# A change to a kernel

A Trainium2 kernel in Tile. Each change is traced through the code before it is run; then its result is given, and at the end why.

## The inputs

From the reference program:

~~~python
D_MODEL = 1024
BATCH = 1
SEQ = 2048
DEPTH = 1
D_MIX = D_MODEL
HEAD_DIM = 64
N_Q_HEADS = 8
N_KV_HEADS = 2
Q_PER_KV = N_Q_HEADS // N_KV_HEADS
D_ATTN = N_Q_HEADS * HEAD_DIM
D_CONV = D_MIX - D_ATTN
CONV_WIDTH = 31
WINDOW = 128
BLOCK = 128
N_BUCKETS = 32
MAX_EXACT = N_BUCKETS // 2
MAX_DISTANCE = 128
D_FF = int(math.ceil(8 * D_MODEL / 3 / 256) * 256)
EPS = 1e-6
D_Q = N_Q_HEADS * HEAD_DIM
D_KV = N_KV_HEADS * HEAD_DIM
D_IN = D_Q + 2 * D_KV + 2 * D_CONV
kernel_name = "hymba_conformer_swa_sink_hybrid"
_drawn_inputs = setup_inputs
def setup_inputs(seed: int = 0) -> dict:
    key = jax.random.key(seed)
    ks = jax.random.split(key, 20)
    f = jnp.float32
    nrm = lambda k, shp, sc: jax.random.normal(k, shp, f) * sc
    gain = lambda k, n: 1.0 + 0.05 * jax.random.normal(k, (n,), f)
    return {
        "x": jax.random.normal(ks[0], (BATCH, SEQ, D_MODEL), f),
        "mix_pre_g": gain(ks[1], D_MODEL),
        "mix_post_g": gain(ks[2], D_MODEL),
        "ffn_pre_g": gain(ks[3], D_MODEL),
        "ffn_post_g": gain(ks[4], D_MODEL),
        "w_in": nrm(ks[5], (D_MODEL, D_IN), D_MODEL ** -0.5),
        "conv_dw": nrm(ks[6], (CONV_WIDTH, D_CONV), CONV_WIDTH ** -0.5),
        "conv_dw_b": nrm(ks[7], (D_CONV,), 0.02),
        "conv_ln_g": gain(ks[8], D_CONV),
        "conv_ln_b": nrm(ks[9], (D_CONV,), 0.02),
        "w_conv_pw": nrm(ks[10], (D_CONV, D_CONV), D_CONV ** -0.5),
        "attn_sinks": nrm(ks[11], (N_Q_HEADS,), 0.5),
        "rel_bias": nrm(ks[12], (N_BUCKETS, N_Q_HEADS), 0.5),
        "w_out": nrm(ks[13], (D_MIX, D_MODEL), D_MIX ** -0.5),
        "w_gate": nrm(ks[14], (D_MODEL, D_FF), D_MODEL ** -0.5),
        "w_up": nrm(ks[15], (D_MODEL, D_FF), D_MODEL ** -0.5),
        "w_down": nrm(ks[16], (D_FF, D_MODEL), D_FF ** -0.5),
    }
def setup_inputs(seed=0):
    import zlib
    import numpy as np
    out = dict(_drawn_inputs(seed))
    spreads = {}
    factors = {'conv_ln_b': 3.676, 'attn_sinks': 8.0}
    for name, (base, spread) in spreads.items():
        noise = np.random.default_rng([zlib.crc32(name.encode()), seed]).standard_normal(out[name].shape)
        drawn = base * np.exp(spread * noise) if base else spread * noise
        out[name] = __import__('jax').numpy.asarray(drawn.astype(out[name].dtype))
    for name, factor in factors.items():
        out[name] = (out[name] * factor).astype(out[name].dtype)
    return out
~~~

## The kernel

This version passes the check below.

~~~python
import math
from contextlib import ExitStack
import numpy as np
import concourse.bacc as bacc
import concourse.bass as bass
import concourse.tile as tile
from concourse import bass_utils, mybir
from concourse._compat import with_exitstack
from concourse.masks import make_identity
F32 = mybir.dt.float32
F32R = mybir.dt.float32r
BF16 = mybir.dt.bfloat16
I32 = mybir.dt.int32
AF = mybir.ActivationFunctionType
ALU = mybir.AluOpType
PSUM = bass.MemoryType.PSUM
DRAM = bass.MemoryType.DRAM
S = 2048
D = 1024
DFF = 2816
P = 128
T = 512
NT = S // T
KC = D // P
NF = DFF // P
TAPS = 31
HALO = TAPS - 1
EPS = 1e-6
NEG = -1e30
W3 = 3 * P
@with_exitstack
def layer_kernel(ctx, tc, x, cols, rows, sinks, relb, onehot, exch, w_in, w_pw, w_out, w_gate, w_up, w_down, out):
    nc = tc.nc
    ctx.enter_context(nc.allow_non_contiguous_dma(reason="broadcast and skewed constant loads"))
    cst = ctx.enter_context(tc.tile_pool(name="cst", bufs=1))
    sb = ctx.enter_context(tc.tile_pool(name="sb", bufs=1))
    ps = ctx.enter_context(tc.tile_pool(name="ps", bufs=1, space=PSUM))
    dr = ctx.enter_context(tc.tile_pool(name="dr", bufs=1, space=DRAM))
    uid = [0]
    lab = ["X0"]
    def nm(s):
        uid[0] += 1
        return f"{s}@{lab[0]}_{uid[0]}"
    def f4(shape=(P, D), dt=F32):
        return sb.tile(list(shape), dt, tag="f4", name=nm("f4"), bufs=10)
    def hl():
        return sb.tile([P, 2, T], F32R, tag="hl", name=nm("hl"), bufs=16)
    def mid(shape=(P, 2, T), dt=F32R):
        return sb.tile(list(shape), dt, tag="mid", name=nm("mid"), bufs=6)
    def f2(shape=(P, T), dt=F32):
        return sb.tile(list(shape), dt, tag="f2", name=nm("f2"), bufs=8)
    def sm(n, dt=F32):
        return sb.tile([P, n], dt, tag="sm", name=nm("sm"), bufs=24)
    def bank(tag, bufs):
        return ps.tile([P, T], F32, tag=tag, name=nm(tag), bufs=bufs)
    mm = lambda: bank("mm", 3)
    tr = lambda: bank("tr", 4)
    cv = lambda: bank("cv", 1)
    act = nc.scalar.activation
    stt = nc.vector.scalar_tensor_tensor
    vtt = nc.vector.tensor_tensor
    vts = nc.vector.tensor_scalar
    ptt = nc.gpsimd.tensor_tensor
    mat = nc.tensor.matmul
    def weight(src):
        raw = sb.tile([P, D], F32, tag="raw", name=nm("raw"), bufs=3)
        nc.sync.dma_start(raw, src)
        w = sb.tile([P, 2, D], F32R, tag="w", name=nm("w"), bufs=4)
        act(w[:, 0], raw, AF.Copy)
        ptt(w[:, 1], raw, w[:, 0].bitcast(F32), ALU.subtract)
        return w
    def rsqrt(ssq, n, mean_over):
        v = sm(n)
        y = sm(n)
        t = sm(n)
        vts(v, ssq, 1.0 / mean_over, EPS, ALU.mult, ALU.add)
        vts(y.bitcast(I32), v.bitcast(I32), 1, None, ALU.logical_shift_right)
        vts(y.bitcast(I32), y.bitcast(I32), -1, 0x5F3759DF, ALU.mult, ALU.add)
        for _ in range(3):
            vtt(t, y, y, ALU.mult)
            stt(t, v, -0.5, t, ALU.mult, ALU.mult)
            stt(y, t, 1.5, y, ALU.add, ALU.mult)
        return y
    def three(o, pairs):
        n = 3 * len(pairs)
        i = 0
        for (sh, sl), (mh, ml) in pairs:
            for a, b in ((sh, mh), (sh, ml), (sl, mh)):
                mat(o, a, b, start=i == 0, stop=i == n - 1)
                i += 1
    ident = cst.tile([P, P], F32, name="ident")
    make_identity(nc, ident)
    NCOL = cols.shape[1]
    colt = cst.tile([P, NCOL], F32, name="colt")
    nc.sync.dma_start(colt, cols)
    g_pre = colt[:, 0:8]
    g_ffn = colt[:, 8:16]
    dwb = colt[:, 16:20]
    ln_g = colt[:, 20:24]
    ln_b = colt[:, 24:28]
    dw = colt[:, 28 : 28 + 4 * TAPS].rearrange("p (c j) -> p c j", c=4)
    half = cst.tile([P, 4 * TAPS + 8], F32, name="half")
    dwh = half[:, : 4 * TAPS].rearrange("p (c j) -> p c j", c=4)
    vts(dwh, dw, 0.5, None, ALU.mult)
    lnh = half[:, 4 * TAPS :]
    vts(lnh, colt[:, 20:28], 0.5, None, ALU.mult)
    snk = cst.tile([P, 8], F32, name="snk")
    nc.sync.dma_start(snk, sinks.partition_broadcast(P))
    nsnk = cst.tile([P, 8], F32, name="nsnk")
    vts(nsnk, snk, -1.0, None, ALU.mult)
    mixT = dr.tile([KC, P, S], F32, name="mixT")
    h_scr = dr.tile([S, D], F32, name="h_scr")
    flip = f2((P, P))
    nc.sync.dma_start(flip, exch)
    rel = cst.tile([33, 8], F32, name="rel")
    nc.vector.memset(rel, 1.0)
    nc.sync.dma_start(rel[0:32], relb)
    oh = f2((P, W3))
    nc.sync.dma_start(oh[0:33], onehot)
    pb = tr()
    mat(pb[0:8, 0:W3], rel, oh[0:33], start=True, stop=True)
    bs = f2((P, W3))
    nc.vector.tensor_copy(bs[0:8], pb[0:8, 0:W3])
    b_scr = dr.tile([8, W3], F32, name="b_scr")
    nc.sync.dma_start(b_scr, bs[0:8])
    bias = []
    for g in range(2):
        t = mid((P, 4, 256), F32)
        rev = f4()
        src = b_scr[4 * g : 4 * g + 4]
        nc.sync.dma_start(
            rev.rearrange("p (h k) -> p h k", h=4),
            bass.AP(tensor=src.tensor, offset=src.offset, ap=[[1, P], [W3, 4], [1, 256]]),
        )
        for n in range(2):
            o = tr()
            mat(o, flip, rev[:, n * T : (n + 1) * T], start=True, stop=True)
            nc.vector.tensor_copy(t.rearrange("p h k -> p (h k)")[:, n * T : (n + 1) * T], o)
        bias.append(t)
    kz = []
    for g in range(2):
        o = 64 * (1 - g)
        row = []
        for _ in range(2):
            k = mid((P, T + P), F32R)
            nc.gpsimd.memset(k[o : o + 64].bitcast(F32), 0.0)
            nc.gpsimd.memset(k[64 * g : 64 * g + 64, 0:P].bitcast(F32), 0.0)
            row.append(k)
        kz.append(row)
    vtok = cst.tile([P, 5, P], F32, name="vtok")
    glu_scr = dr.tile([4, P, S], F32, name="glu_scr")
    hn_scr = dr.tile([S, D], F32, name="hn_scr")
    qs = {}
    def transpose_split(xs, g):
        hn = []
        for k in range(KC):
            b = tr()
            for s in range(4):
                nc.tensor.transpose(b[:, s * P : (s + 1) * P], xs(s, k), ident)
            hk = hl()
            act(hk[:, 0], b, AF.Copy, scale=g[:, k : k + 1])
            stt(hk[:, 1], b, g[:, k : k + 1], hk[:, 0].bitcast(F32), ALU.mult, ALU.subtract)
            hn.append(hk)
        return hn
    def stage_a(t, before_kv):
        L = f"A{t}"
        lab[0] = L
        xs = []
        ssq = sm(4)
        for s in range(4):
            xt = f4()
            r0 = t * T + s * P
            nc.sync.dma_start(xt, x[r0 : r0 + P])
            j = f2((P, D), BF16)
            act(j, xt, AF.Square, accum_out=ssq[:, s : s + 1])
            xs.append(xt)
        r = rsqrt(ssq, 4, D)
        for s in range(4):
            act(xs[s], xs[s], AF.Copy, scale=r[:, s : s + 1])
        hn = transpose_split(lambda s, k: xs[s][:, k * P : (k + 1) * P], g_pre)
        yield 3.5
        lab[0] = L
        def proj(u):
            w = weight(w_in[u]).rearrange("p a (k c) -> p a k c", c=P)
            o = mm()
            three(o, [((w[:, 0, k], w[:, 1, k]), (hn[k][:, 0], hn[k][:, 1])) for k in range(KC)])
            return o
        for c in range(4):
            og = proj(2 * c)
            th = f2()
            act(th, og, AF.Tanh, scale=0.5)
            yield 5.2
            lab[0] = L
            oa = proj(2 * c + 1)
            g = f2()
            stt(g, th, 1.0, oa, ALU.add, ALU.mult)
            nc.sync.dma_start(glu_scr[c, :, t * T : (t + 1) * T], g)
            yield 5.2
            lab[0] = L
        before_kv()
        lab[0] = L
        ok = proj(8)
        for g in range(2):
            sl = slice(64 * g, 64 * g + 64)
            kh, kl = kz[g]
            if t:
                act(kh[sl, 0:P], kh[sl, T : T + P].bitcast(F32), AF.Copy)
                act(kl[sl, 0:P], kl[sl, T : T + P].bitcast(F32), AF.Copy)
            act(kh[sl, P:], ok[sl], AF.Copy)
            vtt(kl[sl, P:], ok[sl], kh[sl, P:].bitcast(F32), ALU.subtract)
        yield 5.2
        lab[0] = L
        ov = proj(9)
        vt = f2()
        act(vt, ov, AF.Copy)
        pv = tr()
        for s in range(4):
            nc.tensor.transpose(pv[:, s * P : (s + 1) * P], vt[:, s * P : (s + 1) * P], ident)
        if t:
            nc.vector.tensor_copy(vtok[:, 0], vtok[:, 4])
        nc.vector.tensor_copy(vtok[:, 1:5].rearrange("p a b -> p (a b)"), pv)
        yield 5.6
        lab[0] = L
        q = []
        for i in range(4):
            oq = proj(10 + i)
            qi = hl()
            act(qi[:, 0], oq, AF.Copy, scale=0.125)
            stt(qi[:, 1], oq, 0.125, qi[:, 0].bitcast(F32), ALU.mult, ALU.subtract)
            q.append(qi)
            yield 5.2
            lab[0] = L
        qs[t] = q
    def stage_b(t):
        L = f"B{t}"
        q = qs[t]
        for b in range(4):
            lab[0] = L
            first = t == 0 and b == 0
            lo = P if first else 0
            tok = slice(b * P, (b + 1) * P)
            win = slice(b * P, b * P + 256)
            mx = sm(8)
            pr = [f4((P, 4, 256)) for _ in range(2)]
            for i in range(4):
                o = tr().rearrange("p (g k) -> p g k", g=2)
                for g in range(2):
                    kh, kl = kz[g]
                    three(o[:, g], [((q[i][:, 0, tok], q[i][:, 1, tok]), (kh[:, win], kl[:, win]))])
                for g in range(2):
                    nc.vector.tensor_tensor_reduce(
                        out=pr[g][:, i, lo:],
                        in0=o[:, g, lo:],
                        in1=bias[g][:, i, lo:],
                        op0=ALU.add,
                        op1=ALU.max,
                        scale=1.0,
                        scalar=NEG,
                        accum_out=mx[:, 4 * g + i : 4 * g + i + 1],
                    )
                yield 0.65
                lab[0] = L
            negm = sm(8)
            stt(negm, mx, -1.0, nsnk, ALU.mult, ALU.min)
            es = sm(8)
            vtt(es, negm, snk, ALU.add)
            act(es, es, AF.Exp)
            den = sm(8)
            for g in range(2):
                for i in range(4):
                    h = 4 * g + i
                    act(
                        pr[g][:, i, lo:],
                        pr[g][:, i, lo:],
                        AF.Exp,
                        bias=negm[:, h : h + 1],
                        accum_out=den[:, h : h + 1],
                    )
            vtt(den, den, es, ALU.add)
            rd = sm(8)
            nc.vector.reciprocal(rd, den)
            yield 0.65
            pt = []
            for g in range(2):
                lab[0] = L
                ptt(
                    pr[g][:, :, lo:],
                    pr[g][:, :, lo:],
                    rd[:, 4 * g : 4 * g + 4].unsqueeze(2).to_broadcast([P, 4, 256 - lo]),
                    ALU.mult,
                )
                pg = f4((P, 2, T))
                for kb in range(1 if first else 0, 2):
                    o = tr()
                    for i in range(4):
                        nc.tensor.transpose(o[:, i * P : (i + 1) * P], pr[g][:, i, kb * P : (kb + 1) * P], ident)
                    act(pg[:, kb], o, AF.Copy)
                pt.append(pg)
                yield 0.9
            lab[0] = L
            o = tr()
            for kb in range(1 if first else 0, 2):
                for g in range(2):
                    sl = slice(64 * g, 64 * g + 64)
                    mat(o[sl], vtok[:, b + kb, sl], pt[g][:, kb], start=first or kb == 0, stop=kb == 1)
            at = f2()
            act(at, o, AF.Copy)
            c0 = t * T + b * P
            nc.sync.dma_start(
                mixT[0:4, :, c0 : c0 + P].rearrange("c p t -> p c t"), at.rearrange("p (c t) -> p c t", c=4)
            )
            yield 1.8
    def stage_c(t):
        L = f"C{t}"
        yt = sb.tile([P, 4, 4 * P], F32, tag="yt", name=f"yt@{L}", bufs=1)
        for c in range(4):
            lab[0] = L
            g = sb.tile([P, HALO + T], F32, tag="glu", name=nm("glu"), bufs=2)
            if t == 0:
                nc.vector.memset(g[:, 0:HALO], 0.0)
                nc.sync.dma_start(g[:, HALO:], glu_scr[c, :, 0:T])
            else:
                nc.sync.dma_start(g, glu_scr[c, :, t * T - HALO : (t + 1) * T])
            y = cv()
            vts(y, g[:, 0:T], dwh[:, c, 0:1], dwb[:, c : c + 1], ALU.mult, ALU.add)
            for j in range(1, TAPS):
                stt(y, g[:, j : j + T], dwh[:, c, j : j + 1], y, ALU.mult, ALU.add)
                yield 0.68
                lab[0] = L
            yc = f2()
            act(yc, y, AF.Copy)
            yield 0.68
            lab[0] = L
            b = tr()
            for s in range(4):
                nc.tensor.transpose(b[:, s * P : (s + 1) * P], yc[:, s * P : (s + 1) * P], ident)
            act(yt[:, :, c * P : (c + 1) * P], b.rearrange("p (s c) -> p s c", c=P), AF.Copy)
            yield 0.1
        lab[0] = L
        mv = sm(8).rearrange("p (s a) -> p s a", a=2)
        for s in range(4):
            st = sm(6)
            nc.vector.bn_stats(st, yt[:, s])
            nc.vector.bn_aggr(mv[:, s], st)
        r = rsqrt(mv[:, :, 1], 4, 1.0)
        nmr = sm(4)
        stt(nmr, mv[:, :, 0], -1.0, r, ALU.mult, ALU.mult)
        yield 4
        lab[0] = L
        for s in range(4):
            act(yt[:, s], yt[:, s], AF.Identity, scale=r[:, s : s + 1], bias=nmr[:, s : s + 1])
        sc = []
        for c in range(4):
            b = tr()
            for s in range(4):
                nc.tensor.transpose(b[:, s * P : (s + 1) * P], yt[:, s, c * P : (c + 1) * P], ident)
            th = f2()
            act(th, b, AF.Tanh, scale=lnh[:, c : c + 1], bias=lnh[:, 4 + c : 5 + c])
            v = f2()
            act(v, b, AF.Identity, scale=ln_g[:, c : c + 1], bias=ln_b[:, c : c + 1])
            stt(v, th, 1.0, v, ALU.add, ALU.mult)
            h = hl()
            act(h[:, 0], v, AF.Copy)
            ptt(h[:, 1], v, h[:, 0].bitcast(F32), ALU.subtract)
            sc.append(h)
            yield 2
            lab[0] = L
        for mp in range(2):
            w = weight(w_pw[mp]).rearrange("p a (m k c) -> p a m k c", m=2, c=P)
            for m in range(2):
                o = mm()
                three(o, [((w[:, 0, m, k], w[:, 1, m, k]), (sc[k][:, 0], sc[k][:, 1])) for k in range(4)])
                z = f2()
                act(z, o, AF.Copy, scale=0.5)
                nc.sync.dma_start(mixT[4 + 2 * mp + m, :, t * T : (t + 1) * T], z)
                yield 2
                lab[0] = L
    def ss(s):
        return slice((s % 4) * P, (s % 4 + 1) * P)
    def block_matmul(acc, units, ng, L):
        for s in range(len(acc)):
            for n in range(2):
                lab[0] = L
                o = tr()
                cs = slice(n * T, (n + 1) * T)
                three(o, [((a[s // 4][:, 0, ss(s)], a[s // 4][:, 1, ss(s)]), (w[:, 0, cs], w[:, 1, cs])) for a, w in units])
                if ng == 0:
                    nc.vector.tensor_copy(acc[s][:, cs], o)
                else:
                    vtt(acc[s][:, cs], acc[s][:, cs], o, ALU.add)
                yield 0.65 * len(units)
    def post_scale(acc, g_row):
        n = len(acc)
        ssq = sm(n)
        for s in range(n):
            j = f2((P, D), BF16)
            act(j, acc[s], AF.Square, accum_out=ssq[:, s : s + 1])
        r = rsqrt(ssq, n, D)
        gb = f4()
        nc.sync.dma_start(gb, rows[g_row].partition_broadcast(P))
        for s in range(n):
            stt(acc[s], acc[s], r[:, s : s + 1], gb, ALU.mult, ALU.mult)
    def stage_w(w, spill, G):
        L = f"W{w}"
        lab[0] = L
        acc = [f4() for _ in range(4)]
        for gi in range(KC // G):
            units = []
            for c in range(G * gi, G * gi + G):
                lab[0] = L
                m = f2()
                nc.sync.dma_start(m, mixT[c, :, w * T : (w + 1) * T])
                a = hl()
                act(a[:, 0], m, AF.Copy)
                vtt(a[:, 1], m, a[:, 0].bitcast(F32), ALU.subtract)
                units.append(([a], weight(w_out[c])))
            yield from block_matmul(acc, units, gi, L)
        lab[0] = L
        post_scale(acc, 0)
        ssq = sm(4)
        hs = []
        for s in range(4):
            xt = f4()
            r0 = w * T + s * P
            nc.sync.dma_start(xt, x[r0 : r0 + P])
            ptt(acc[s], xt, acc[s], ALU.add)
            nc.sync.dma_start(h_scr[r0 : r0 + P], acc[s])
            j = f2((P, D), BF16)
            act(j, acc[s], AF.Square, accum_out=ssq[:, s : s + 1])
        r = rsqrt(ssq, 4, D)
        for s in range(4):
            act(acc[s], acc[s], AF.Copy, scale=r[:, s : s + 1])
            if spill:
                r0 = w * T + s * P
                nc.sync.dma_start(hn_scr[r0 : r0 + P], acc[s])
        yield 0.1
        hns[w] = acc
    def load_hn(w):
        lab[0] = f"W{w}"
        parts = {}
        def get(s, k):
            n = k // 4
            if (s, n) not in parts:
                parts[s, n] = xt = f2()
                r0 = w * T + s * P
                nc.sync.dma_start(xt, hn_scr[r0 : r0 + P, n * T : (n + 1) * T])
            return parts[s, n][:, (k % 4) * P : (k % 4 + 1) * P]
        return get
    hns = {}
    def stage_f(ws, make_hn, finish=None):
        L = f"F{ws[0]}"
        lab[0] = L
        nsub = 4 * len(ws)
        acc = []
        hn_t = []
        mids = {}
        def gate_up(f):
            lab[0] = L
            wg = weight(w_gate[f]).rearrange("p a (k c) -> p a k c", c=P)
            wu = weight(w_up[f]).rearrange("p a (k c) -> p a k c", c=P)
            sgs = []
            for hi in range(len(ws)):
                if len(hn_t) <= hi:
                    hn_t.append(make_hn[hi]())
                lab[0] = L
                hn = hn_t[hi]
                o = mm()
                three(o, [((wg[:, 0, k], wg[:, 1, k]), (hn[k][:, 0], hn[k][:, 1])) for k in range(KC)])
                sg = f2()
                act(sg, o, AF.Silu)
                sgs.append(sg)
                yield 5.2
            ms = []
            for hn, sg in zip(hn_t, sgs):
                lab[0] = L
                o = mm()
                three(o, [((wu[:, 0, k], wu[:, 1, k]), (hn[k][:, 0], hn[k][:, 1])) for k in range(KC)])
                vtt(sg, sg, o, ALU.mult)
                m = mid()
                act(m[:, 0], sg, AF.Copy)
                ptt(m[:, 1], sg, m[:, 0].bitcast(F32), ALU.subtract)
                ms.append(m)
                yield 5.2
            mids[f] = ms
        for f in range(NF + 1):
            if f < NF:
                yield from gate_up(f)
            elif finish:
                finish()
            if f % 2 == 0 and f:
                lab[0] = L
                wd = [weight(w_down[j]) for j in (f - 2, f - 1)]
                if f == 2:
                    acc += [f4() for _ in range(nsub)]
                yield from block_matmul(acc, [(mids[j], w) for j, w in zip((f - 2, f - 1), wd)], f // 2 - 1, L)
        for hi, w in enumerate(ws):
            lab[0] = L
            a = acc[4 * hi : 4 * hi + 4]
            post_scale(a, 1)
            for s in range(4):
                ht = f4()
                r0 = w * T + s * P
                nc.sync.dma_start(ht, h_scr[r0 : r0 + P])
                vtt(ht, ht, a[s], ALU.add)
                nc.sync.dma_start(out[r0 : r0 + P], ht)
    class Lane:
        def __init__(self, rate):
            self.rate = rate
            self.items = []
            self.credit = 0.0
            self.done = set()
        def add(self, name, gen, needs=None):
            self.items.append((name, gen, needs))
        def pump(self, dt):
            self.credit = min(self.credit + dt * self.rate, 6.0)
            while self.items and self.credit > 0:
                name, gen, needs = self.items[0]
                if needs and not needs():
                    self.credit = 0.0
                    return
                try:
                    self.credit -= next(gen)
                except StopIteration:
                    self.done.add(name)
                    self.items.pop(0)
        def until(self, name):
            while name not in self.done:
                assert self.items, name
                n, gen, needs = self.items[0]
                assert not needs or needs(), n
                for _ in gen:
                    pass
                self.done.add(n)
                self.items.pop(0)
    lb = Lane(0.65)
    lc = Lane(0.8)
    lw = Lane(0.5)
    lanes = [lb, lc, lw]
    def run(gen):
        for c in gen:
            for lane in lanes:
                lane.pump(c)
    for t in range(NT):
        run(stage_a(t, (lambda: lb.until(f"B{t-1}")) if t else (lambda: None)))
        lb.add(f"B{t}", stage_b(t))
        lc.add(f"C{t}", stage_c(t))
    lc.until("C0")
    run(stage_w(0, False, 2))
    lb.until("B3")
    for w in range(1, NT):
        lw.add(f"W{w}", stage_w(w, True, 1), lambda w=w: f"C{w}" in lc.done)
    def make(w, loaded):
        def go():
            if w not in hns or loaded:
                lw.until(f"W{w}")
            return transpose_split(load_hn(w) if loaded else (lambda s, k: hns[w][s][:, k * P : (k + 1) * P]), g_ffn)
        return go
    def fin0():
        lc.until("C3")
        lw.until("W3")
    pre = {}
    def fin1():
        pre[3] = make(3, True)()
    run(stage_f([0], [make(0, False)], fin0))
    run(stage_f([1, 2], [make(1, True), make(2, True)], fin1))
    run(stage_f([3], [lambda: pre[3]]))
def _bucket_onehot():
    d = np.arange(P)
    df = np.maximum(d, 1).astype(np.float32)
    large = 16 + (np.log(df / np.float32(16)) / np.float32(math.log(8)) * np.float32(16)).astype(np.int32)
    bucket = np.where(d < 16, d, np.minimum(large, 31))
    oh = np.zeros((33, W3), np.float32)
    oh[32] = NEG
    j = 255 - d
    oh[bucket, j] = 1.0
    oh[32, j] = 0.0
    return oh
def kernel(x, mix_pre_g, mix_post_g, ffn_pre_g, ffn_post_g, w_in, conv_dw, conv_dw_b,
           conv_ln_g, conv_ln_b, w_conv_pw, attn_sinks, rel_bias, w_out,
           w_gate, w_up, w_down):
    f = lambda a: np.asarray(a)
    cc = np.ascontiguousarray
    col = lambda a, n: f(a).reshape(n, P).T
    cols = cc(np.concatenate([
        col(mix_pre_g, 8), col(ffn_pre_g, 8), col(conv_dw_b, 4), col(conv_ln_g, 4), col(conv_ln_b, 4),
        f(conv_dw).reshape(TAPS, 4, P).transpose(2, 1, 0).reshape(P, 4 * TAPS)], axis=1))
    rows = cc(np.stack([f(mix_post_g), f(ffn_post_g)]))
    ar = np.arange(P)
    units = []
    for c in range(4):
        units += [1280 + P * c + ar, 768 + P * c + ar]
    units += [512 + ar, 640 + ar]
    pair = lambda i: np.concatenate([64 * i + np.arange(64), 64 * (4 + i) + np.arange(64)])
    units += [pair(i) for i in range(4)]
    wi = f(w_in)[:, np.concatenate(units)]
    def kblocks(w):
        n = w.shape[1] // P
        return cc(w.reshape(-1, P, n, P).transpose(2, 1, 0, 3).reshape(n, P, -1))
    wo = f(w_out)[np.concatenate([pair(i) for i in range(4)] + [np.arange(512, 1024)])]
    wp = kblocks(f(w_conv_pw)).reshape(2, 2, P, 512).transpose(0, 2, 1, 3).reshape(2, P, D)
    args = [
        ("x", cc(f(x).reshape(S, D))),
        ("cols", cols),
        ("rows", rows),
        ("sinks", cc(f(attn_sinks))),
        ("relb", cc(f(rel_bias))),
        ("onehot", _bucket_onehot()),
        ("exch", cc(np.eye(P, dtype=np.float32)[::-1])),
        ("w_in", kblocks(wi)),
        ("w_pw", cc(wp)),
        ("w_out", cc(wo.reshape(KC, P, D))),
        ("w_gate", kblocks(f(w_gate))),
        ("w_up", kblocks(f(w_up))),
        ("w_down", cc(f(w_down).reshape(NF, P, D))),
    ]
    nc = bacc.Bacc("TRN2", target_bir_lowering=False, num_devices=1)
    aps = [nc.dram_tensor(n, a.shape, F32, kind="ExternalInput").ap() for n, a in args]
    out = nc.dram_tensor("out", (S, D), F32, kind="ExternalOutput").ap()
    with tile.TileContext(nc) as tc:
        layer_kernel(tc, *aps, out)
    nc.finalize()
    res = bass_utils.run_bass_kernel_spmd(nc, [dict(args)], core_ids=[0])
    return res.results[0]["out"].reshape(1, S, D)
~~~

## The check

Each version is built for the chip and then run in the instruction-level simulator with its race detector on. The run must end, and the outputs must be finite and agree with the reference within bounds. A version can fail by a data race, a semaphore race, a deadlock, NaN or inf, wrong values, a read of memory that it has not written, or a refusal by the build. The simulator fills memory that was never written with NaN and refuses most reads of bytes that still belong to an earlier tile. Tile gives a tile its slot at its first write; tiles of one tag take their slots in the order in which the code first writes them, while other ready work may be reordered; a deadlock over slots is found when the kernel is built.

## Change 1, to the kernel above

~~~diff
--- before.py
+++ after.py
@@ -41,20 +41,22 @@
     def nm(s):
         uid[0] += 1
         return f"{s}@{lab[0]}_{uid[0]}"
-    def f4(shape=(P, D), dt=F32):
-        return sb.tile(list(shape), dt, tag="f4", name=nm("f4"), bufs=10)
-    def hl():
-        return sb.tile([P, 2, T], F32R, tag="hl", name=nm("hl"), bufs=16)
-    def mid(shape=(P, 2, T), dt=F32R):
-        return sb.tile(list(shape), dt, tag="mid", name=nm("mid"), bufs=6)
-    def f2(shape=(P, T), dt=F32):
-        return sb.tile(list(shape), dt, tag="f2", name=nm("f2"), bufs=8)
+    BUFS = dict(x=4, p=4, wx=1, gb=2, hl=8, ql=4, chl=5, mid=6, fa=3, at=2, fc=3, glu=2, yt=1, raw=2, w=6)
+    def t_(tag, shape, dt=F32):
+        return sb.tile(list(shape), dt, tag=tag, name=nm(tag), bufs=BUFS[tag])
+    def f4(tag, shape=(P, D)):
+        return t_(tag, shape)
+    def f2(tag, shape=(P, T)):
+        return t_(tag, shape)
+    def hl(tag):
+        return t_(tag, (P, 2, T), F32R)
     def sm(n, dt=F32):
-        return sb.tile([P, n], dt, tag="sm", name=nm("sm"), bufs=24)
+        return sb.tile([P, n], dt, tag="sm" + lab[0][0], name=nm("sm"), bufs=12)
     def bank(tag, bufs):
         return ps.tile([P, T], F32, tag=tag, name=nm(tag), bufs=bufs)
-    mm = lambda: bank("mm", 3)
-    tr = lambda: bank("tr", 4)
+    mm = lambda: bank("mm", 4)
+    tr = lambda: bank("tr", 2)
+    ct = lambda: bank("ct", 1)
     cv = lambda: bank("cv", 1)
     act = nc.scalar.activation
     stt = nc.vector.scalar_tensor_tensor
@@ -62,13 +64,18 @@
     vts = nc.vector.tensor_scalar
     ptt = nc.gpsimd.tensor_tensor
     mat = nc.tensor.matmul
-    def weight(src):
-        raw = sb.tile([P, D], F32, tag="raw", name=nm("raw"), bufs=3)
-        nc.sync.dma_start(raw, src)
-        w = sb.tile([P, 2, D], F32R, tag="w", name=nm("w"), bufs=4)
+    def split_w(raw, tag):
+        w = hl(tag)
         act(w[:, 0], raw, AF.Copy)
         ptt(w[:, 1], raw, w[:, 0].bitcast(F32), ALU.subtract)
         return w
+    def weight(src):
+        raw = t_("raw", (P, 2, T))
+        nc.sync.dma_start(raw, src)
+        return [split_w(raw[:, n], "w") for n in range(2)]
+    def kweight(src):
+        hs = weight(src.rearrange("p (a b) -> p a b", a=2))
+        return [(hs[k // 4][:, 0, (k % 4) * P : (k % 4 + 1) * P], hs[k // 4][:, 1, (k % 4) * P : (k % 4 + 1) * P]) for k in range(KC)]
     def rsqrt(ssq, n, mean_over):
         v = sm(n)
         y = sm(n)
@@ -110,23 +117,23 @@
     vts(nsnk, snk, -1.0, None, ALU.mult)
     mixT = dr.tile([KC, P, S], F32, name="mixT")
     h_scr = dr.tile([S, D], F32, name="h_scr")
-    flip = f2((P, P))
+    flip = f2("fa", (P, P))
     nc.sync.dma_start(flip, exch)
     rel = cst.tile([33, 8], F32, name="rel")
     nc.vector.memset(rel, 1.0)
     nc.sync.dma_start(rel[0:32], relb)
-    oh = f2((P, W3))
+    oh = f2("fa", (P, W3))
     nc.sync.dma_start(oh[0:33], onehot)
     pb = tr()
     mat(pb[0:8, 0:W3], rel, oh[0:33], start=True, stop=True)
-    bs = f2((P, W3))
+    bs = f2("fa", (P, W3))
     nc.vector.tensor_copy(bs[0:8], pb[0:8, 0:W3])
     b_scr = dr.tile([8, W3], F32, name="b_scr")
     nc.sync.dma_start(b_scr, bs[0:8])
     bias = []
     for g in range(2):
-        t = mid((P, 4, 256), F32)
-        rev = f4()
+        t = t_("mid", (P, 4, 256))
+        rev = f4("x")
         src = b_scr[4 * g : 4 * g + 4]
         nc.sync.dma_start(
             rev.rearrange("p (h k) -> p h k", h=4),
@@ -137,27 +144,21 @@
             mat(o, flip, rev[:, n * T : (n + 1) * T], start=True, stop=True)
             nc.vector.tensor_copy(t.rearrange("p h k -> p (h k)")[:, n * T : (n + 1) * T], o)
         bias.append(t)
-    kz = []
-    for g in range(2):
-        o = 64 * (1 - g)
-        row = []
-        for _ in range(2):
-            k = mid((P, T + P), F32R)
-            nc.gpsimd.memset(k[o : o + 64].bitcast(F32), 0.0)
-            nc.gpsimd.memset(k[64 * g : 64 * g + 64, 0:P].bitcast(F32), 0.0)
-            row.append(k)
-        kz.append(row)
+    kz = cst.tile([P, 2, P + T], F32R, name="kz")
+    nc.gpsimd.memset(kz[:, :, 0:P].bitcast(F32), 0.0)
+    junk = cst.tile([P, D], BF16, name="junk")
     vtok = cst.tile([P, 5, P], F32, name="vtok")
     glu_scr = dr.tile([4, P, S], F32, name="glu_scr")
     hn_scr = dr.tile([S, D], F32, name="hn_scr")
     qs = {}
-    def transpose_split(xs, g):
+    def transpose_split(xs, g, tags):
         hn = []
         for k in range(KC):
-            b = tr()
+            tag = tags[k]
+            b = mm()
             for s in range(4):
                 nc.tensor.transpose(b[:, s * P : (s + 1) * P], xs(s, k), ident)
-            hk = hl()
+            hk = hl(tag)
             act(hk[:, 0], b, AF.Copy, scale=g[:, k : k + 1])
             stt(hk[:, 1], b, g[:, k : k + 1], hk[:, 0].bitcast(F32), ALU.mult, ALU.subtract)
             hn.append(hk)
@@ -168,31 +169,30 @@
         xs = []
         ssq = sm(4)
         for s in range(4):
-            xt = f4()
+            xt = f4("x")
             r0 = t * T + s * P
             nc.sync.dma_start(xt, x[r0 : r0 + P])
-            j = f2((P, D), BF16)
-            act(j, xt, AF.Square, accum_out=ssq[:, s : s + 1])
+            act(junk, xt, AF.Square, accum_out=ssq[:, s : s + 1])
             xs.append(xt)
         r = rsqrt(ssq, 4, D)
         for s in range(4):
             act(xs[s], xs[s], AF.Copy, scale=r[:, s : s + 1])
-        hn = transpose_split(lambda s, k: xs[s][:, k * P : (k + 1) * P], g_pre)
+        hn = transpose_split(lambda s, k: xs[s][:, k * P : (k + 1) * P], g_pre, ["hl"] * 8)
         yield 3.5
         lab[0] = L
         def proj(u):
-            w = weight(w_in[u]).rearrange("p a (k c) -> p a k c", c=P)
+            w = kweight(w_in[u])
             o = mm()
-            three(o, [((w[:, 0, k], w[:, 1, k]), (hn[k][:, 0], hn[k][:, 1])) for k in range(KC)])
+            three(o, [(w[k], (hn[k][:, 0], hn[k][:, 1])) for k in range(KC)])
             return o
         for c in range(4):
             og = proj(2 * c)
-            th = f2()
+            th = f2("fa")
             act(th, og, AF.Tanh, scale=0.5)
             yield 5.2
             lab[0] = L
             oa = proj(2 * c + 1)
-            g = f2()
+            g = f2("fa")
             stt(g, th, 1.0, oa, ALU.add, ALU.mult)
             nc.sync.dma_start(glu_scr[c, :, t * T : (t + 1) * T], g)
             yield 5.2
@@ -200,20 +200,16 @@
         before_kv()
         lab[0] = L
         ok = proj(8)
-        for g in range(2):
-            sl = slice(64 * g, 64 * g + 64)
-            kh, kl = kz[g]
-            if t:
-                act(kh[sl, 0:P], kh[sl, T : T + P].bitcast(F32), AF.Copy)
-                act(kl[sl, 0:P], kl[sl, T : T + P].bitcast(F32), AF.Copy)
-            act(kh[sl, P:], ok[sl], AF.Copy)
-            vtt(kl[sl, P:], ok[sl], kh[sl, P:].bitcast(F32), ALU.subtract)
+        if t:
+            act(kz[:, :, 0:P], kz[:, :, T : T + P].bitcast(F32), AF.Copy)
+        act(kz[:, 0, P:], ok, AF.Copy)
+        vtt(kz[:, 1, P:], ok, kz[:, 0, P:].bitcast(F32), ALU.subtract)
         yield 5.2
         lab[0] = L
         ov = proj(9)
-        vt = f2()
+        vt = f2("fa")
         act(vt, ov, AF.Copy)
-        pv = tr()
+        pv = mm()
         for s in range(4):
             nc.tensor.transpose(pv[:, s * P : (s + 1) * P], vt[:, s * P : (s + 1) * P], ident)
         if t:
@@ -224,7 +220,7 @@
         q = []
         for i in range(4):
             oq = proj(10 + i)
-            qi = hl()
+            qi = hl("ql")
             act(qi[:, 0], oq, AF.Copy, scale=0.125)
             stt(qi[:, 1], oq, 0.125, qi[:, 0].bitcast(F32), ALU.mult, ALU.subtract)
             q.append(qi)
@@ -241,12 +237,12 @@
             tok = slice(b * P, (b + 1) * P)
             win = slice(b * P, b * P + 256)
             mx = sm(8)
-            pr = [f4((P, 4, 256)) for _ in range(2)]
+            pr = [f4("p", (P, 4, 256)) for _ in range(2)]
             for i in range(4):
                 o = tr().rearrange("p (g k) -> p g k", g=2)
                 for g in range(2):
-                    kh, kl = kz[g]
-                    three(o[:, g], [((q[i][:, 0, tok], q[i][:, 1, tok]), (kh[:, win], kl[:, win]))])
+                    sl = slice(64 * g, 64 * g + 64)
+                    three(o[:, g], [((q[i][sl, 0, tok], q[i][sl, 1, tok]), (kz[sl, 0, win], kz[sl, 1, win]))])
                 for g in range(2):
                     nc.vector.tensor_tensor_reduce(
                         out=pr[g][:, i, lo:],
@@ -283,13 +279,10 @@
             pt = []
             for g in range(2):
                 lab[0] = L
-                ptt(
-                    pr[g][:, :, lo:],
-                    pr[g][:, :, lo:],
-                    rd[:, 4 * g : 4 * g + 4].unsqueeze(2).to_broadcast([P, 4, 256 - lo]),
-                    ALU.mult,
-                )
-                pg = f4((P, 2, T))
+                for i in range(4):
+                    h = 4 * g + i
+                    vts(pr[g][:, i, lo:], pr[g][:, i, lo:], rd[:, h : h + 1], None, ALU.mult)
+                pg = f4("p", (P, 2, T))
                 for kb in range(1 if first else 0, 2):
                     o = tr()
                     for i in range(4):
@@ -303,7 +296,7 @@
                 for g in range(2):
                     sl = slice(64 * g, 64 * g + 64)
                     mat(o[sl], vtok[:, b + kb, sl], pt[g][:, kb], start=first or kb == 0, stop=kb == 1)
-            at = f2()
+            at = f2("at")
             act(at, o, AF.Copy)
             c0 = t * T + b * P
             nc.sync.dma_start(
@@ -312,10 +305,11 @@
             yield 1.8
     def stage_c(t):
         L = f"C{t}"
-        yt = sb.tile([P, 4, 4 * P], F32, tag="yt", name=f"yt@{L}", bufs=1)
+        lab[0] = L
+        yt = t_("yt", (P, 4, 4 * P))
         for c in range(4):
             lab[0] = L
-            g = sb.tile([P, HALO + T], F32, tag="glu", name=nm("glu"), bufs=2)
+            g = t_("glu", (P, HALO + T))
             if t == 0:
                 nc.vector.memset(g[:, 0:HALO], 0.0)
                 nc.sync.dma_start(g[:, HALO:], glu_scr[c, :, 0:T])
@@ -327,11 +321,11 @@
                 stt(y, g[:, j : j + T], dwh[:, c, j : j + 1], y, ALU.mult, ALU.add)
                 yield 0.68
                 lab[0] = L
-            yc = f2()
+            yc = f2("fc")
             act(yc, y, AF.Copy)
             yield 0.68
             lab[0] = L
-            b = tr()
+            b = ct()
             for s in range(4):
                 nc.tensor.transpose(b[:, s * P : (s + 1) * P], yc[:, s * P : (s + 1) * P], ident)
             act(yt[:, :, c * P : (c + 1) * P], b.rearrange("p (s c) -> p s c", c=P), AF.Copy)
@@ -351,85 +345,96 @@
             act(yt[:, s], yt[:, s], AF.Identity, scale=r[:, s : s + 1], bias=nmr[:, s : s + 1])
         sc = []
         for c in range(4):
-            b = tr()
+            b = ct()
             for s in range(4):
                 nc.tensor.transpose(b[:, s * P : (s + 1) * P], yt[:, s, c * P : (c + 1) * P], ident)
-            th = f2()
+            th = f2("fc")
             act(th, b, AF.Tanh, scale=lnh[:, c : c + 1], bias=lnh[:, 4 + c : 5 + c])
-            v = f2()
+            v = f2("fc")
             act(v, b, AF.Identity, scale=ln_g[:, c : c + 1], bias=ln_b[:, c : c + 1])
             stt(v, th, 1.0, v, ALU.add, ALU.mult)
-            h = hl()
+            h = hl("chl")
             act(h[:, 0], v, AF.Copy)
             ptt(h[:, 1], v, h[:, 0].bitcast(F32), ALU.subtract)
             sc.append(h)
             yield 2
             lab[0] = L
-        for mp in range(2):
-            w = weight(w_pw[mp]).rearrange("p a (m k c) -> p a m k c", m=2, c=P)
-            for m in range(2):
-                o = mm()
-                three(o, [((w[:, 0, m, k], w[:, 1, m, k]), (sc[k][:, 0], sc[k][:, 1])) for k in range(4)])
-                z = f2()
-                act(z, o, AF.Copy, scale=0.5)
-                nc.sync.dma_start(mixT[4 + 2 * mp + m, :, t * T : (t + 1) * T], z)
-                yield 2
-                lab[0] = L
+        for m in range(4):
+            raw = f2("fc")
+            nc.sync.dma_start(raw, w_pw[m])
+            w = split_w(raw, "chl").rearrange("p a (k c) -> p a k c", c=P)
+            o = ct()
+            three(o, [((w[:, 0, k], w[:, 1, k]), (sc[k][:, 0], sc[k][:, 1])) for k in range(4)])
+            z = f2("fc")
+            act(z, o, AF.Copy, scale=0.5)
+            nc.sync.dma_start(mixT[4 + m, :, t * T : (t + 1) * T], z)
+            yield 2
+            lab[0] = L
     def ss(s):
         return slice((s % 4) * P, (s % 4 + 1) * P)
-    def block_matmul(acc, units, ng, L):
+    def block_half(acc, units, n, first, L, bank_of):
+        cs = slice(n * T, (n + 1) * T)
         for s in range(len(acc)):
+            lab[0] = L
+            o = bank_of()
+            three(o, [((a[s // 4][:, 0, ss(s)], a[s // 4][:, 1, ss(s)]), (w[:, 0], w[:, 1])) for a, w in units])
+            if first:
+                nc.vector.tensor_copy(acc[s][:, cs], o)
+            else:
+                vtt(acc[s][:, cs], acc[s][:, cs], o, ALU.add)
+            yield 0.65 * len(units)
+    def load_gb(row):
+        gb = []
+        for n in range(2):
+            t = f2("gb")
+            nc.sync.dma_start(t, rows[row, n * T : (n + 1) * T].partition_broadcast(P))
+            gb.append(t)
+        return gb
+    def post_scale(acc, gb, r):
+        for n in range(2):
+            cs = slice(n * T, (n + 1) * T)
+            stt(acc[:, cs], acc[:, cs], r, gb[n], ALU.mult, ALU.mult)
+    def stage_w(w, spill, G, atag, htag, mtag, bank_of):
+        L = f"W{w}"
+        lab[0] = L
+        acc = [f4(atag) for _ in range(4)]
+        for gi in range(KC // G):
+            lab[0] = L
+            aa = []
+            for c in range(G * gi, G * gi + G):
+                m = f2(mtag)
+                nc.sync.dma_start(m, mixT[c, :, w * T : (w + 1) * T])
+                a = hl(htag)
+                act(a[:, 0], m, AF.Copy)
+                vtt(a[:, 1], m, a[:, 0].bitcast(F32), ALU.subtract)
+                aa.append([a])
+            if G == 1:
+                wh = [[x] for x in weight(w_out[gi].rearrange("p (a b) -> p a b", a=2))]
             for n in range(2):
                 lab[0] = L
-                o = tr()
-                cs = slice(n * T, (n + 1) * T)
-                three(o, [((a[s // 4][:, 0, ss(s)], a[s // 4][:, 1, ss(s)]), (w[:, 0, cs], w[:, 1, cs])) for a, w in units])
-                if ng == 0:
-                    nc.vector.tensor_copy(acc[s][:, cs], o)
-                else:
-                    vtt(acc[s][:, cs], acc[s][:, cs], o, ALU.add)
-                yield 0.65 * len(units)
-    def post_scale(acc, g_row):
-        n = len(acc)
-        ssq = sm(n)
-        for s in range(n):
-            j = f2((P, D), BF16)
-            act(j, acc[s], AF.Square, accum_out=ssq[:, s : s + 1])
-        r = rsqrt(ssq, n, D)
-        gb = f4()
-        nc.sync.dma_start(gb, rows[g_row].partition_broadcast(P))
-        for s in range(n):
-            stt(acc[s], acc[s], r[:, s : s + 1], gb, ALU.mult, ALU.mult)
-    def stage_w(w, spill, G):
-        L = f"W{w}"
-        lab[0] = L
-        acc = [f4() for _ in range(4)]
-        for gi in range(KC // G):
-            units = []
-            for c in range(G * gi, G * gi + G):
-                lab[0] = L
-                m = f2()
-                nc.sync.dma_start(m, mixT[c, :, w * T : (w + 1) * T])
-                a = hl()
-                act(a[:, 0], m, AF.Copy)
-                vtt(a[:, 1], m, a[:, 0].bitcast(F32), ALU.subtract)
-                units.append(([a], weight(w_out[c])))
-            yield from block_matmul(acc, units, gi, L)
-        lab[0] = L
-        post_scale(acc, 0)
+                ws = wh[n] if G == 1 else weight(w_out[2 * gi : 2 * gi + 2, :, n * T : (n + 1) * T].rearrange("c p t -> p c t"))
+                yield from block_half(acc, list(zip(aa, ws)), n, gi == 0, L, bank_of)
+        lab[0] = L
+        gb = load_gb(0)
         ssq = sm(4)
-        hs = []
-        for s in range(4):
-            xt = f4()
+        for s in range(4):
+            act(junk, acc[s], AF.Square, accum_out=ssq[:, s : s + 1])
+        r = rsqrt(ssq, 4, D)
+        ssq2 = sm(4)
+        for s in range(4):
+            lab[0] = L
+            post_scale(acc[s], gb, r[:, s : s + 1])
+            xt = f4("wx")
             r0 = w * T + s * P
             nc.sync.dma_start(xt, x[r0 : r0 + P])
             ptt(acc[s], xt, acc[s], ALU.add)
             nc.sync.dma_start(h_scr[r0 : r0 + P], acc[s])
-            j = f2((P, D), BF16)
-            act(j, acc[s], AF.Square, accum_out=ssq[:, s : s + 1])
-        r = rsqrt(ssq, 4, D)
-        for s in range(4):
-            act(acc[s], acc[s], AF.Copy, scale=r[:, s : s + 1])
+            act(junk, acc[s], AF.Square, accum_out=ssq2[:, s : s + 1])
+            yield 0.1
+        lab[0] = L
+        r2 = rsqrt(ssq2, 4, D)
+        for s in range(4):
+            act(acc[s], acc[s], AF.Copy, scale=r2[:, s : s + 1])
             if spill:
                 r0 = w * T + s * P
                 nc.sync.dma_start(hn_scr[r0 : r0 + P], acc[s])
@@ -441,7 +446,7 @@
         def get(s, k):
             n = k // 4
             if (s, n) not in parts:
-                parts[s, n] = xt = f2()
+                parts[s, n] = xt = f2("fc" if (s % 2) else "at")
                 r0 = w * T + s * P
                 nc.sync.dma_start(xt, hn_scr[r0 : r0 + P, n * T : (n + 1) * T])
             return parts[s, n][:, (k % 4) * P : (k % 4 + 1) * P]
@@ -456,8 +461,8 @@
         mids = {}
         def gate_up(f):
             lab[0] = L
-            wg = weight(w_gate[f]).rearrange("p a (k c) -> p a k c", c=P)
-            wu = weight(w_up[f]).rearrange("p a (k c) -> p a k c", c=P)
+            wg = kweight(w_gate[f])
+            wu = kweight(w_up[f])
             sgs = []
             for hi in range(len(ws)):
                 if len(hn_t) <= hi:
@@ -465,8 +470,8 @@
                 lab[0] = L
                 hn = hn_t[hi]
                 o = mm()
-                three(o, [((wg[:, 0, k], wg[:, 1, k]), (hn[k][:, 0], hn[k][:, 1])) for k in range(KC)])
-                sg = f2()
+                three(o, [(wg[k], (hn[k][:, 0], hn[k][:, 1])) for k in range(KC)])
+                sg = f2("fa")
                 act(sg, o, AF.Silu)
                 sgs.append(sg)
                 yield 5.2
@@ -474,9 +479,9 @@
             for hn, sg in zip(hn_t, sgs):
                 lab[0] = L
                 o = mm()
-                three(o, [((wu[:, 0, k], wu[:, 1, k]), (hn[k][:, 0], hn[k][:, 1])) for k in range(KC)])
+                three(o, [(wu[k], (hn[k][:, 0], hn[k][:, 1])) for k in range(KC)])
                 vtt(sg, sg, o, ALU.mult)
-                m = mid()
+                m = hl("mid")
                 act(m[:, 0], sg, AF.Copy)
                 ptt(m[:, 1], sg, m[:, 0].bitcast(F32), ALU.subtract)
                 ms.append(m)
@@ -489,22 +494,29 @@
                 finish()
             if f % 2 == 0 and f:
                 lab[0] = L
-                wd = [weight(w_down[j]) for j in (f - 2, f - 1)]
                 if f == 2:
-                    acc += [f4() for _ in range(nsub)]
-                yield from block_matmul(acc, [(mids[j], w) for j, w in zip((f - 2, f - 1), wd)], f // 2 - 1, L)
+                    acc += [f4("x" if s < 4 else "p") for s in range(nsub)]
+                for n in range(2):
+                    lab[0] = L
+                    wd = weight(w_down[f - 2 : f, :, n * T : (n + 1) * T].rearrange("c p t -> p c t"))
+                    yield from block_half(acc, [(mids[j], w) for j, w in zip((f - 2, f - 1), wd)], n, f == 2, L, tr)
+        lab[0] = L
+        gb = load_gb(1)
         for hi, w in enumerate(ws):
-            lab[0] = L
-            a = acc[4 * hi : 4 * hi + 4]
-            post_scale(a, 1)
             for s in range(4):
-                ht = f4()
+                a = acc[4 * hi + s]
+                ssq = sm(1)
+                act(junk, a, AF.Square, accum_out=ssq)
+                r = rsqrt(ssq, 1, D)
+                post_scale(a, gb, r)
+                ht = f4("wx")
                 r0 = w * T + s * P
                 nc.sync.dma_start(ht, h_scr[r0 : r0 + P])
-                vtt(ht, ht, a[s], ALU.add)
-                nc.sync.dma_start(out[r0 : r0 + P], ht)
+                vtt(a, ht, a, ALU.add)
+                nc.sync.dma_start(out[r0 : r0 + P], a)
     class Lane:
-        def __init__(self, rate):
+        def __init__(self, rate, lag):
+            self.lag = lag
             self.rate = rate
             self.items = []
             self.credit = 0.0
@@ -519,7 +531,10 @@
                     self.credit = 0.0
                     return
                 try:
+                    p0 = tc.cur_priority
+                    tc.cur_priority = p0 + self.lag
                     self.credit -= next(gen)
+                    tc.cur_priority = p0
                 except StopIteration:
                     self.done.add(name)
                     self.items.pop(0)
@@ -532,9 +547,9 @@
                     pass
                 self.done.add(n)
                 self.items.pop(0)
-    lb = Lane(0.65)
-    lc = Lane(0.8)
-    lw = Lane(0.5)
+    lb = Lane(0.65, 0)
+    lc = Lane(0.8, 300)
+    lw = Lane(0.5, 0)
     lanes = [lb, lc, lw]
     def run(gen):
         for c in gen:
@@ -545,24 +560,26 @@
         lb.add(f"B{t}", stage_b(t))
         lc.add(f"C{t}", stage_c(t))
     lc.until("C0")
-    run(stage_w(0, False, 2))
+    run(stage_w(0, False, 2, "x", "hl", "fa", mm))
     lb.until("B3")
     for w in range(1, NT):
-        lw.add(f"W{w}", stage_w(w, True, 1), lambda w=w: f"C{w}" in lc.done)
+        lw.add(f"W{w}", stage_w(w, True, 1, "p", "ql", "at", tr), lambda w=w: f"C{w}" in lc.done)
+    TG = {0: ["hl"] * 8, 1: ["hl"] * 8, 2: ["ql"] * 4 + ["chl"] * 4, 3: ["hl"] * 8}
     def make(w, loaded):
         def go():
             if w not in hns or loaded:
                 lw.until(f"W{w}")
-            return transpose_split(load_hn(w) if loaded else (lambda s, k: hns[w][s][:, k * P : (k + 1) * P]), g_ffn)
+            return transpose_split(load_hn(w) if loaded else (lambda s, k: hns[w][s][:, k * P : (k + 1) * P]), g_ffn, TG[w])
         return go
     def fin0():
         lc.until("C3")
         lw.until("W3")
+        pre[1] = make(1, True)()
     pre = {}
     def fin1():
         pre[3] = make(3, True)()
     run(stage_f([0], [make(0, False)], fin0))
-    run(stage_f([1, 2], [make(1, True), make(2, True)], fin1))
+    run(stage_f([1, 2], [lambda: pre[1], make(2, True)], fin1))
     run(stage_f([3], [lambda: pre[3]]))
 def _bucket_onehot():
     d = np.arange(P)
@@ -597,7 +614,7 @@
         n = w.shape[1] // P
         return cc(w.reshape(-1, P, n, P).transpose(2, 1, 0, 3).reshape(n, P, -1))
     wo = f(w_out)[np.concatenate([pair(i) for i in range(4)] + [np.arange(512, 1024)])]
-    wp = kblocks(f(w_conv_pw)).reshape(2, 2, P, 512).transpose(0, 2, 1, 3).reshape(2, P, D)
+    wp = kblocks(f(w_conv_pw))
     args = [
         ("x", cc(f(x).reshape(S, D))),
         ("cols", cols),
~~~

### Trace

1. Hunks in order.
- Pools: per-use tags from `BUFS`; `sm` gets a tag per stage letter with 12 slots; PSUM mm=4, tr=2, ct=1, cv=1.
- `weight` returns two halves of tag "w" (4 KiB each, 6 slots); `kweight` slices them per k.
- Setup: `flip`, `oh`, `bs` go to "fa" (3 slots), bias to "mid", `rev` to "x".
- `kz` becomes one `[P,2,640]` constant with no zeroed half; `junk` is one shared tile.
- `transpose_split` uses `mm()` and a tag per k.
- stage_a: "x", "fa", "ql"; `kz` written over all partitions.
- stage_b: `pr`, `pg` on "p"; score matmuls slice partitions `sl`; scaling moves from `ptt` to `vts`.
- stage_c: "fc", "chl", `ct()`; `w_pw` per m.
- `block_half`, `load_gb`, new `stage_w`; `load_hn` parts on "fc"/"at".
- stage_f: acc on "x"/"p", `wd` per half, new epilogue.
- Lane priority lag; `TG`; `pre[1]` made in `fin0`; host `wp` unshuffled.

2. Does PSUM fit? 4+2+1+1 = 8 banks of 8. It fits exactly.

3. Does SBUF fit? KiB per partition: x 16, p 16, wx 4, gb 4, hl 32, ql 16, chl 20, mid 24, fa 6, at 4, fc 6, glu 2×2176 B, yt 8, raw 8, w 24. The whole-KiB tags give 188 KiB = 192512 B; with glu, 196864 B. Constants: ident 512, colt 608, half 544, snk, nsnk, rel 96, kz 5120, junk 2048, vtok 2560 = 11488 B. `sm`: letters A, B, C, W, F, 12 slots of 32 B each = 1920 B. Total 210272 B against about 208 KiB = 212992 B. About 2.7 KB remains, so the sum is under the limit.

4. Setup slots. `flip`, `oh`, `bs` take the three "fa" slots; `flip` is released after the bias matmuls, before `th` of A0 needs a slot. Bias holds two of six "mid" slots until B3 ends; F0 needs `mids[0]`, `mids[1]`, `mids[2]` before the first down matmul, three of the four free.

5. Weight shapes. `w_in[u]` is `[P,1024]` in k-blocks; half `k // 4`, columns `(k % 4)*P` gives block k. `w_pw[m]` from `kblocks` is `[P,512]`, four k-blocks, matching `raw = f2("fc")`. For `w_out[2gi:2gi+2, :, cols]` as `p c t`, list entry c pairs with `aa[c]`. For G=1, `wh[n]` is column half n. The indices agree. In `gate_up`, wg and wu take four "w" slots; `wd` takes two; a pumped `stage_w` weight waits only on earlier-traced readers.

6. `kz`. `memset(kz[:, :, 0:P])` covers the halo read at t=0, b=0, `win` 0:256; columns P: are written by `act(kz[:, 0, P:], ok…)` and `vtt(kz[:, 1, P:]…)`. For t>0 columns 512:640 copy to 0:128, disjoint, after `before_kv()` traced B(t-1). Every byte read is written.

7. Score matmuls: do they share a bank across row tiles? `o = tr().rearrange("p (g k) -> p g k", g=2)` is one bank. For g=0 the operands are `q[i][0:64]` and `kz[0:64]`, output columns 0:256 on 128 partitions. For g=1 they are `q[i][64:128]` and `kz[64:128]`, output columns 256:512 on the same 128 partitions. The Trainium skill, "TensorE: Matmul & The Clock Gate", takes the row tile from the operands' start partition, so these are row tiles 0 and 64, which can run concurrently. The Trainium skill, "PSUM — Partial Sum Buffer", states that two row tiles writing one bank and quadrant collide and that software must synchronise them. Tile gives two TensorE writes only queue order. Before the change both groups used K=128 with a zeroed half, one row tile. The third matmul of g=0 is followed directly by the first of g=1 with no wait between: a bank conflict at B0, b=0, i=0, and on every later block. This is met only if the kernel builds and runs.

8. The value side of the same lines: g=0 completes its three matmuls before g=1's `start` clears the bits, and the columns are disjoint, so the flags hold. The AV matmuls use K=128 and outputs `o[0:64]`, `o[64:128]`, different quadrants, unchanged.

9. stage_b slots. Per block "p" holds pr0, pr1, pg0, pg1 = 4 of 4; all have their last reader, the AV matmul at the latest, traced before the next block's writes. "tr" with 2 slots: each `o` is consumed before two more are opened. "ql": q of tile t is written after `lb.until(B(t-1))`. `smB` per block: mx, negm, es, den, rd = 5 of 12. No cycle here.

10. stage_c. "chl": sc takes 4, `w` the fifth, released after its `three`. "fc": `raw` then `z`, or `th` then `v`, at most 2 live of 3. `smC`: mv, four `st`, three from rsqrt, nmr = 9. `ct` serialises but each use is drained before the next.

11. `load_hn`: how many parts are live at once? In `transpose_split`, k=0 calls `get(0..3, 0)`: s=0, 2 on "at" (2 slots), s=1, 3 on "fc". They stay live through k=3. At k=4 the n=1 parts wait for those releases, which depend on transposes k≤3 traced earlier. This closes when C and W are finished, as `fin0` ensures with `lc.until("C3")` and `lw.until("W3")`.

12. `pre[1]` in `fin0`. At f=22 it writes eight "hl" tiles. `hn_t[0]` of F0 holds all eight, last read in `gate_up(21)`, already traced. The slots free. In F1, `make(2)` uses "ql"×4 and "chl"×4, both idle by then. `fin1` reuses "hl" after `gate_up(21)` of F1 in the same way.

13. "x" in F0. `hns[0]` acc holds 4 slots until the f=0 transposes; F0's acc is first written at f=2. W0's acc follows A3's `xs`. W1 on "p" starts after `lb.until("B3")`; W2's acc follows W1's spill. In F1, acc 0–3 on "x" wait for F0's output DMAs, acc 4–7 on "p" follow W3. No slot is held by a later-traced reader.

14. "mid" in F1, two tiles per f: f=0, 1, 2 give 6 tiles before the down matmul at f=2, with bias released, 6 of 6. It frees 4; f=3, 4 add 4 to the 2 of f=2, 6 again. The count reaches the limit again at each even f through f=20.

15. "gb", 2 slots. W stages pumped during F0 load `gb` and finish by `fin0`; F0's `load_gb(1)` comes after. "wx" with one slot is written and consumed per s. `junk` is written only by ScalarE and Tile tracks the overwrites. In the F epilogue `smF` takes four tiles per s, none held across s.

16. Priority lag. On `StopIteration` `tc.cur_priority` is not restored, which shifts scheduling only. Same-tag first writes keep code order, and steps 9–15 found each slot wait pointing at earlier code, so no deadlock follows from the printed lines, though several pools sit exactly at their count.

17. Weighing. Space fits with a thin margin; a build refusal or slot deadlock remains possible but is not shown. The row-tile conflict of step 7 occurs on every schedule, at the first attention block, with no line ordering the two writes. The forecast is a PSUM bank conflict reported as a data race.

Verdict before the run: it fails with a data race (chance of passing: 14 in 100).

### Result

The version failed with a data race.

~~~text
PsumBankConflict: PSUM bank conflict (core 0): PE WRITE(tr@B0_135_827) and the earlier PE WRITE(tr@B0_135_827) both use PSUM bank 0, partitions 0-31, and nothing orders them: the earlier instruction is PE instruction #402 and engine PE is only synchronized with PE instructions through #385. PSUM collision: two Tensor Engine matmuls from different row tiles (stationary operands at SBUF partitions 0 and 64, tiling mode 64x128) write the same PSUM bank quadrant (partitions 0-127 and 0-127) without ordering. The PE array runs different row tiles of one tiling mode concurrently; on trn2 this is NRT error 1004 (PSUM_COLLISION) at 4 or more fp32 columns per matmul and silently wrong sums at 1-2 columns.
Prior Instruction I-830 :  PE Matmult out=[dt.float32@tr@B0_135_827_set:[[512, 128], [1, 256]]] in=[dt.float32r@kz_113_set:[[1280, 64], [1, 256]], dt.float32r@ql@A0_96_644_set+512:[[1024, 64], [1, 128]]] start_tensor_calc=False stop_tensor_calc=True tile_size=(64, 128) tile_position=(0, 0) 
Current Instruction I-831 :  PE Matmult out=[dt.float32@tr@B0_135_827_set+256:[[512, 128], [1, 256]]] in=[dt.float32r@kz_113_set+81920:[[1280, 64], [1, 256]], dt.float32r@ql@A0_96_644_set+65536:[[1024, 64], [1, 128]]] start_tensor_calc=True stop_tensor_calc=False tile_size=(64, 128) tile_position=(64, 0) 
~~~

## Trying a fix

Step 7 found this fault: the message's PE writes I-830 (`kz[0:64]`, row tile 0) and I-831 (`kz[64:128]`, row tile 64) both fill `tr@B0_135_827` in bank 0. Each `g` needs its own `tr` tile, and the two slots provide that without a ninth bank.

~~~diff
--- before.py
+++ after.py
@@ -240,12 +240,11 @@
             pr = [f4("p", (P, 4, 256)) for _ in range(2)]
             for i in range(4):
-                o = tr().rearrange("p (g k) -> p g k", g=2)
                 for g in range(2):
+                    o = tr()
                     sl = slice(64 * g, 64 * g + 64)
-                    three(o[:, g], [((q[i][sl, 0, tok], q[i][sl, 1, tok]), (kz[sl, 0, win], kz[sl, 1, win]))])
-                for g in range(2):
+                    three(o[:, 0:256], [((q[i][sl, 0, tok], q[i][sl, 1, tok]), (kz[sl, 0, win], kz[sl, 1, win]))])
                     nc.vector.tensor_tensor_reduce(
                         out=pr[g][:, i, lo:],
-                        in0=o[:, g, lo:],
+                        in0=o[:, lo:256],
                         in1=bias[g][:, i, lo:],
                         op0=ALU.add,
~~~

Two live `tr` tiles never share a bank, and a reused slot waits for the VectorE reduce, which itself waited for the three matmuls. PSUM stays at 8 banks and SBUF is unchanged. Score tiles double from 4 to 8 per block on two slots, but each is read before the next is written, so no slot cycle appears. The main risk is a later fault that the stopped run never reached. Chance of passing: 85 in 100.

The patched version passed the check.

The passing run confirms that the conflict is gone and that nothing later in the program trips the check; it was not run on a chip. The patch cures the fault and keeps the 64-partition slices. It gives up some look-ahead: the two `tr` slots now hold one `i` instead of two. The forecast's "each is read before the next is written" is false: the `g=1` tile can be written before the `g=0` tile is read.

## Why change 1 failed

The deciding rule comes from the Trainium skill, "PSUM — Partial Sum Buffer": different row tiles may not access one bank at the same time, and software must synchronise them. Before the change, `kh[:, win]` and `q[i][:, 0, tok]` spanned 128 partitions, `kh` with a zeroed half, so one row tile wrote the shared bank. The fault is not confined to the simulator: with 256 columns per matmul, that page gives error 1004 (not run on a chip).

The trace in hindsight. The forecast was right, and step 7 decided it. Step 8 is false where it says that `g=0` completes its three matmuls before the `start` of `g=1`: that is only their order in the queue, and the message shows that I-831, a `start`, is not ordered after I-830, the last of the three. Step 11 overstates the waits: "fc" has three slots and the first parts take two, so the first n=1 part on "fc" can take the third without waiting for their release. In step 3 the 544 B of `half` is right, as the 528 B of 132 fp32 padded to a multiple of 32, and leaving out the `X` letter is right, since no `sm` call uses it; only the limit, about 208 KiB, was approximate. Step 16 rested partly on unseen handling of `tc.cur_priority`. The result settles space and slots: the kernel built, so SBUF fits and no slot deadlock was found. The patched version differs from the failing one only in the score loop, which supports steps 5, 6, 9, 10 and 12–15, and the absence of a deadlock in step 11, in the simulator.

To carry over. When a change cuts matmul operands to partition slices that start in different row groups (0, 32, 64 or 96), such as 0 and 64 here, check whether the resulting row tiles write the same PSUM bank and quadrant. Between row tiles of one tiling mode, disjoint columns and queue order do not separate them; a PSUM tile per row tile does, and so does a wait for the earlier matmul's completion.
